# A change to a kernel

A Trainium2 kernel in raw Bass. Each change is traced through the code before it is run; then its result is given, and at the end why.

## The inputs

From the reference program:

~~~python
D_MODEL = 1024
BATCH = 1
SEQ = 256
DEPTH = 2
CHUNK = 64
EPS = 1e-6
F32 = jnp.float32
SC_WIDTH = 512
SC_KERNEL = 3
SSM_D_INNER = 1024
SSM_HEAD_DIM = 64
SSM_HEADS = SSM_D_INNER // SSM_HEAD_DIM
SSM_GROUPS = 4
SSM_STATE = 128
SSM_CONV = 4
SSM_CONV_DIM = SSM_D_INNER + 2 * SSM_GROUPS * SSM_STATE
GM_WIDTH = 512
GM_GROUPS = 4
GM_BLOCK = 128
GM_GROUP_DIM = GM_WIDTH // GM_GROUPS
POOL_WIDTH = 512
POOL_WINDOWS = (2, 4, 8, 16)
POOL_GROUP = POOL_WIDTH // len(POOL_WINDOWS)
N_BRANCH = 4
IN_A = 3 * SC_WIDTH
IN_B = SSM_D_INNER + SSM_CONV_DIM + SSM_HEADS
IN_C = 2 * GM_WIDTH
IN_D = POOL_WIDTH
IN_TOTAL = IN_A + IN_B + IN_C + IN_D
D_FF = 2816
N_EXPERTS = 8
TOP_K = 2
D_FF_EXPERT = 3584
N_DENSE = (DEPTH + 1) // 2
N_MOE = DEPTH // 2
kernel_name = "hybrid_parallel_gated_mixers_moe"
~~~

The reference program's inputs, by name, type and shape:

~~~text
x: float32 [1, 256, 1024]
norm1_g: float32 [2, 1024]
w_in: float32 [2, 1024, 6160]
w_gate: float32 [2, 1024, 4096]
sc_conv_w: float32 [2, 3, 512]
ssm_conv_w: float32 [2, 4, 2048]
ssm_conv_b: float32 [2, 2048]
ssm_dt_bias: float32 [2, 16]
ssm_a_log: float32 [2, 16]
ssm_d: float32 [2, 16]
ssm_norm_g: float32 [2, 1024]
gm_ln_g: float32 [2, 512]
gm_ln_b: float32 [2, 512]
gm_ws: float32 [2, 4, 128, 128]
gm_bias: float32 [2, 4, 128]
pool_map: float32 [2, 4, 128, 128]
pool_scale: float32 [2, 512]
w_br_a: float32 [2, 512, 1024]
w_br_b: float32 [2, 1024, 1024]
w_br_c: float32 [2, 512, 1024]
w_br_d: float32 [2, 512, 1024]
w_out: float32 [2, 1024, 1024]
norm2_g: float32 [2, 1024]
ffn_wg: float32 [1, 1024, 2816]
ffn_wu: float32 [1, 1024, 2816]
ffn_wd: float32 [1, 2816, 1024]
router_w: float32 [1, 1024, 8]
moe_wg: float32 [1, 8, 1024, 3584]
moe_wu: float32 [1, 8, 1024, 3584]
moe_wd: float32 [1, 8, 3584, 1024]
final_g: float32 [1024]
~~~

## The kernel

This version passes the check below. Parts that the changes do not touch are left out, as marked.

~~~python
from contextlib import ExitStack
import numpy as np
import concourse.bass as bass
from concourse import mybir
D = 1024
SEQ = 256
DEPTH = 2
P = 128
KT = D // P
TT = SEQ // P
UNIT = 2048
BLOCKS = UNIT // P
EPS = 1e-6
HEADS, HEAD_DIM, GROUPS = 16, 64, 4
SC_BLOCKS, XBC_BLOCKS, Z_BLOCKS = 4, 16, 8
D_FF, D_FFE, EXPERTS = 2816, 3584, 8
SC_K, SSM_K = 3, 4
FF_STEPS = D_FF // (2 * P)
CHUNK_F = 512
CHUNKS = D_FFE // CHUNK_F
ITEM_UNITS = 6 * CHUNKS
MAX_ITEMS = EXPERTS + (2 * SEQ) // (P + 1)
MIN_ITEMS = 2 * SEQ // P
RING = 3
AHEAD = 2
XBC, GU, GV, PD, A_H, A_B, A_C, ZB = 0, 16, 20, 24, 28, 32, 36, 40
N_PROJ = 48
IN_UNITS = N_PROJ // 2
EARLY = ("a", "c", "d")
EARLY_BLOCKS = len(EARLY) * (KT + 4)
EARLY_UNITS = KT * EARLY_BLOCKS // BLOCKS
B_UNITS = KT * KT // BLOCKS
OUT_UNITS = KT * KT // BLOCKS
U_EARLY = IN_UNITS
U_GB = U_EARLY + EARLY_UNITS
U_PB = U_GB + B_UNITS
U_OUT = U_PB + B_UNITS
MIX_UNITS = U_OUT + OUT_UNITS
FF_UNITS = 3 * FF_STEPS
RAW_E = 6
PLAN = (
    ("start", 1), ("dt_row", 1), ("conv0", 1), ("dt_in", 1), ("conv1", 1), ("dt_log", 1), ("conv2", 1), ("dt_out", 1), ("conv3", 2),
    ("xs_T", 1), ("xdt", 1), ("gelu", 1), ("mean", 1), ("var", 1), ("ln", 1), ("v_T", 1), ("spatial", 2), ("pool", 2),
    ("pool_out", 2), ("short", 2), ("z", 1), ("cb0", 1), ("cb1", 1),
    ("seg_in0", 1), ("seg0", 1), ("score0", 1), ("y0", 0), ("seg_in1", 1), ("seg1", 1), ("score1", 1), ("y1", 0),
    ("seg_in2", 1), ("seg2", 1), ("score2", 1), ("y2", 0), ("seg_in3", 1), ("seg3", 1), ("score3", 1), ("y3", 0),
    ("y_sq", 1), ("y_sum", 1), ("y_spread", 1), ("y_norm", 0))
def early_event(layer, e):
    ends = [EARLY_BLOCKS * (n // 2) + (len(EARLY) * KT if n % 2 == 0 else EARLY_BLOCKS) for n in range(2 * KT)]
    own = [n for n in ends if n % BLOCKS]
    return ends[e], (own.index(ends[e]) + 1 + len(own) * layer if ends[e] % BLOCKS else None)
def columns(*parts):
    at, out = 0, {}
    for name, n in parts:
        out[name] = (at, at + n)
        at += n
    return out, at
PAR, N_PAR = columns(
    ("norm1", KT), ("norm2", KT), ("sc_w", SC_K * SC_BLOCKS), ("ssm_w", SSM_K * XBC_BLOCKS),
    ("ssm_b", XBC_BLOCKS), ("dt_bias", HEADS), ("a_log", HEADS), ("d_skip", 8), ("norm_g", 8),
    ("ln_g", 4), ("ln_b", 4), ("pool_scale", 4), ("w_dt", KT * HEADS), ("ws", 4 * P),
    ("gm_bias", 4 * P), ("pool_map", 4 * P))
PAR_FIRST = PAR["ws"][0]
CON, N_CON = columns(
    ("ident", P), ("upto", P), ("ones", P), ("after", P), ("iota", P), ("inv_count", 64),
    ("experts", EXPERTS), ("items", MAX_ITEMS * EXPERTS), ("eps", 1), ("final", KT), ("router", KT * EXPERTS))
def trunk(nc, x_in, par_in, con_in, mix_w, ff_w, moe_w, out):
    f32, f32r, i32, u32 = mybir.dt.float32, mybir.dt.float32r, mybir.dt.int32, mybir.dt.uint32
    ACT, ALU, AX = mybir.ActivationFunctionType, mybir.AluOpType, mybir.AxisListType
    ds = bass.ds
    ctx = ExitStack()
    with ctx:
        def sb(name, shape, dt=f32):
            return ctx.enter_context(nc.sbuf_tensor(name, shape, dt))
        def sem(name):
            return ctx.enter_context(nc.semaphore(name))
# ... lines 77 to 80 left out
        with nc.sbuf_tensor("first_raw", [P, 2, UNIT], f32) as first_raw:
# ... lines 82 to 84 left out
        proj = sb("proj", [P, N_PROJ, SEQ])
        y_hi = sb("y_hi", [P, 12, SEQ], f32r)
        y_lo = sb("y_lo", [P, 12, SEQ], f32r)
        with nc.sbuf_tensor("tmp", [P, 16, SEQ], f32) as tmp:
# ... lines 89 to 93 left out
        scr = sb("scr", [P, 1024])
# ... lines 95 to 98 left out
        PS = ctx.enter_context(nc.psum_tensor("psum", [P, 8, 512], f32))
        def bank(b, n=1):
            return PS[:, b:b + n, :].rearrange("p b n -> p (b n)")
        def tiles(ap, n=SEQ):
            return ap.rearrange("p (t n) -> p t n", n=n)
        def flat(ap):
            return ap.rearrange("p t n -> p (t n)")
        def P_(name, i=0, n=None):
            a, b = PAR[name]
            return par[:, a + i:(b if n is None else a + i + n)]
        def C_(name, i=0, n=None):
            a, b = CON[name]
            return con[:, a + i:(b if n is None else a + i + n)]
        sq, h = proj[:, 24:32, :], proj[:, 32:40, :]
        xdt = flat(tmp[:, 0:8, :]).rearrange("p (t c) -> p t c", t=TT)
# ... lines 114 to 123 left out
        def gate_of(tile):
            at = 8 + 3 * (tile % 2)
            return tmp[:, at:at + 3, :]
# ... lines 127 to 136 left out
        def raw_e(v):
            if v in outside:
                return outside[v]
            n = v % RAW_E
            return raw[:, n, :] if n < RING else flat(proj[:, 8 * (n - RING):8 * (n - RING) + 8, :])
# ... lines 142 to 148 left out
        S = {n: sem(n) for n in (
# ... lines 150 to 160 left out
        PAIRS = KT // 2
        MOE_U = MIX_UNITS + FF_UNITS + MIX_UNITS
        def base_of(layer):
            return layer * (MIX_UNITS + FF_UNITS)
        def item_at(item):
            return 4 + item * ITEM_UNITS
        def last_split(layer, u):
            return layer == DEPTH - 1 and u + AHEAD >= MIX_UNITS
# ... lines 169 to 171 left out
            def load(src, first, j, i=0):
                u = first + j + RING * i
                sp.wait_ge(lo_done, u + 1)
                sp.dma_start(raw[:, (first + j) % RING, :], src).then_inc(raw_landed[(first + j) % RING], 16)
# ... lines 176 to 193 left out
            def load_first(v):
                landed = outside_landed[v] if v in outside else raw_e_landed[v % RAW_E]
                sp.dma_start(raw_e(v), moe_w[v, :, :]).then_inc(landed, 16)
# ... lines 197 to 212 left out
            def load_e(unit, v, after):
                sp.wait_ge(lo_done, RING + MOE_U + after + 1)
                sp.dma_start(raw_e(v), moe_w[ds(unit, 1), :, :].rearrange("a p n -> (a p) n")).then_inc(raw_e_landed[v % RAW_E], 16)
# ... lines 216 to 241 left out
        def _(act):
            A = nc.scalar.activation
            def split(first, j, i=0):
                slot = (first + j) % RING
                u = first + j + RING * i
                act.wait_ge(raw_landed[slot], 16 * ((first + j) // RING + i + 1))
                act.wait_ge(unit_used, u + 1)
                A(hi[:, slot, :], raw[:, slot, :], ACT.Copy).then_inc(hi_done, 1)
            def used(u):
                act.wait_ge(unit_used, RING + u + 1)
            def norm(n, parts=True):
                act.wait_ge(S["norm_sum"], n + 1)
                A(tiles(stat[:, 0:TT], 1), PS[:, 4:4 + TT, 0:1], ACT.Sqrt, bias=C_("eps"), scale=1.0 / D).then_inc(S["std_done"], 1)
                if parts:
                    for q in range(PAIRS):
                        act.wait_ge(S["h_done"], PAIRS * n + q + 1)
                        A(flat(h_hi[:, 2 * q:2 * q + 2, :]), flat(h[:, 2 * q:2 * q + 2, :]), ACT.Copy).then_inc(S["h_hi_done"], 1)
            def mixer_unit(layer, u):
# ... lines 260 to 262 left out
                if u < IN_UNITS:
                    used(b + u)
                    A(flat(proj[:, 2 * u:2 * u + 2, :]), bank(u % 4), ACT.Copy).then_inc(S["win_done"], 1)
                elif u < U_GB:
                    for tile in range(KT):
                        end, count = early_event(layer, 2 * tile)
                        if (end - 1) // BLOCKS == u - U_EARLY:
                            if count:
                                act.wait_ge(S["early_ps"], count)
                            else:
                                used(b + u)
                            if tile >= 2:
                                act.wait_ge(S["early_added"], KT * layer + tile - 1)
                            A(flat(gate_of(tile)), bank(0, 2)[:, 0:3 * SEQ], ACT.Sigmoid).then_inc(S["gate_done"], 1)
                elif u < U_PB:
                    q = u - U_GB
                    used(b + u)
                    if q == 0:
                        act.wait_ge(S["y_ps"], GROUPS * (layer + 1))
                    A(flat(gate_b[:, 2 * q:2 * q + 2, :]), bank(q), ACT.Sigmoid).then_inc(S["gate_b_done"], 1)
                elif u < U_OUT:
                    q = u - U_PB
                    act.wait_ge(S["merge_done"], PAIRS * layer + q + 1)
                    A(flat(h_hi[:, 2 * q:2 * q + 2, :]), flat(merged[:, 2 * q:2 * q + 2, :]), ACT.Copy).then_inc(S["m_hi"], 1)
            def stage(name, layer):
                kind, g = name.rstrip("0123"), int(name[-1]) if name[-1].isdigit() else 0
                if kind == "dt_row":
                    act.wait_ge(S["dt_sum"], layer + 1)
                    A(row[:], bank(6)[0:HEADS, 0:SEQ], ACT.Copy).then_inc(S["dt_row"], 1)
                elif kind == "dt_in":
                    act.wait_ge(par_loaded, 16 * (layer + 1))
                    act.wait_ge(S["a_sc"], layer + 1)
                    A(small[:, 0, 0, :], P_("a_log"), ACT.Exp).then_inc(S["a_exp"], 1)
                    A(small[:, 3, :, :], small[:, 2, :, :], ACT.Exp).then_inc(S["a_exp"], 1)
                elif kind == "dt_log":
                    act.wait_ge(S["dt_w"], layer + 1)
                    A(small[:, 5, :, :], small[:, 4, :, :], ACT.Ln).then_inc(S["dt_ln"], 1)
                elif kind == "conv":
                    for t in range(4 * g, 4 * g + 4):
                        act.wait_ge(S["conv_acc"], XBC_BLOCKS * layer + t + 1)
                        A(proj[:, XBC + t, :], scr[:, (t % 4) * SEQ:(t % 4 + 1) * SEQ], ACT.Silu, bias=P_("ssm_b", t, 1)).then_inc(S["conv_done"], 1)
                elif kind == "gelu":
                    act.wait_ge(S["win_done"], IN_UNITS * layer + 12)
                    A(flat(proj[:, GV:GV + 4, :]), flat(proj[:, GV:GV + 4, :]), ACT.Gelu_apprx_tanh).then_inc(S["gelu_done"], 1)
                    A(flat(proj[:, GU:GU + 4, :]), flat(proj[:, GU:GU + 4, :]), ACT.Gelu_apprx_tanh).then_inc(S["gelu_done"], 1)
                elif kind == "var":
                    act.wait_ge(S["var_sum"], layer + 1)
                    A(stat[:, 0:TT], bank(7)[:, 0:TT], ACT.Sqrt, bias=C_("eps"), scale=1.0 / 512).then_inc(S["v_std"], 1)
                elif kind == "v_T":
                    act.wait_ge(S["v_T"], layer + 1)
                    A(flat(tmp[:, 8:12, :]), bank(4, 2), ACT.Copy).then_inc(S["v_T_sb"], 1)
                elif kind == "spatial":
                    act.wait_ge(S["yc_f"], layer + 1)
                    A(flat(y_hi[:, 4:8, :]), flat(proj[:, GU:GU + 4, :]), ACT.Copy).then_inc(S["yc_hi"], 1)
                elif kind == "pool_out":
                    act.wait_ge(S["yd_f"], layer + 1)
                    A(flat(y_hi[:, 8:12, :]), flat(proj[:, PD:PD + 4, :]), ACT.Copy).then_inc(S["yd_hi"], 1)
                elif kind == "short":
                    act.wait_ge(S["ya_f"], layer + 1)
                    A(flat(y_hi[:, 0:4, :]), flat(proj[:, A_B:A_B + 4, :]), ACT.Copy).then_inc(S["ya_hi"], 1)
                elif kind == "z":
                    act.wait_ge(S["win_done"], IN_UNITS * (layer + 1))
                    A(flat(y_b), flat(y_b), ACT.Silu).then_inc(S["z_done"], 1)
                elif kind == "seg":
                    act.wait_ge(S["seg_done"], GROUPS * layer + g + 1)
                    if layer or g:
                        act.wait_ge(S["y_ps"], GROUPS * layer + g)
                    A(flat(dec0), bank(4, 2), ACT.Exp)
                    A(flat(dec1), bank(6), ACT.Exp).then_inc(S["dec_exp"], 1)
                elif kind == "y_sum":
                    act.wait_ge(S["yb_sum"], layer + 1)
                    A(stat[:], bank(4)[:, 0:2 * GROUPS], ACT.Sqrt, bias=C_("eps"), scale=1.0 / 256).then_inc(S["yb_std"], 1)
                elif kind == "y_norm":
                    for half in range(2):
                        act.wait_ge(S["yb_f"], 2 * layer + half + 1)
                        if half == 0:
                            act.wait_ge(S["early_added"], KT * (layer + 1))
                        A(flat(yb_hi[:, 4 * half:4 * half + 4, :]), flat(y_b[:, 4 * half:4 * half + 4, :]), ACT.Copy).then_inc(S["yb_hi"], 1)
            act.wait_ge(con_loaded, 16)
            for layer in range(DEPTH):
                norm(2 * layer)
                if layer == 0:
                    split(0, 0)
                    split(0, 1)
                u = 0
                for name, n in PLAN:
                    stage(name, layer)
                    for _ in range(n):
                        mixer_unit(layer, u)
                        u += 1
                for u in range(u, MIX_UNITS):
                    mixer_unit(layer, u)
                norm(2 * layer + 1, layer < DEPTH - 1)
                if layer == 0:
                    f0 = MIX_UNITS
                    split(f0, AHEAD)
                    used(f0)
                    A(ff_g, bank(4), ACT.Silu).then_inc(S["silu_done"], 1)
                    split(f0, 1 + AHEAD)
                    with act.Fori(0, FF_STEPS - 1) as i:
                        split(f0, 2 + AHEAD, i)
                        act.wait_ge(unit_used, RING + f0 + 2 + RING * i + 1)
                        act.wait_ge(S["mult_done"], i + 1)
                        A(ff_g, bank(4), ACT.Silu).then_inc(S["silu_done"], 1)
                        split(f0, 3 + AHEAD, i)
                        split(f0, 4 + AHEAD, i)
                    split(f0, FF_UNITS - 1 + AHEAD)
            def split_e(v, item=0):
                if v in outside:
                    act.wait_ge(outside_landed[v], 16)
                else:
                    slot = v % RAW_E
                    first = next(u for u in range(slot, v + 1, RAW_E) if u not in outside)
                    act.wait_ge(raw_e_landed[slot], 16 * ((v - first) // RAW_E + item * (ITEM_UNITS // RAW_E) + 1))
                act.wait_ge(unit_used, MOE_U + v + item * ITEM_UNITS + 1)
                A(hi[:, v % RING, :], raw_e(v), ACT.Copy).then_inc(hi_done, 1)
            def gathered(item):
                act.wait_ge(S["gather_ps"], 2 * item + 1)
                A(flat(xg_hi), bank(2, 2), ACT.Copy).then_inc(S["xg_hi_done"], 1)
# ... lines 382 to 440 left out
        def _(dve):
            V = nc.vector
            dve_n = [0]
            def link(ins):
                dve_n[0] += 1
                ins.then_inc(dve_order, 1)
                dve.wait_ge(dve_order, dve_n[0])
            def split(first, j, i=0):
                slot = (first + j) % RING
                dve.wait_ge(hi_done, first + j + RING * i + 1)
                V.tensor_tensor(lo[:, slot, :], raw[:, slot, :], hi[:, slot, :].bitcast(f32), ALU.subtract).then_inc(lo_done, 1)
            def rest(out_, whole, hi_part, signal):
                V.tensor_tensor(out_, whole, hi_part.bitcast(f32), ALU.subtract).then_inc(signal, 1)
            def squares(q):
                V.tensor_tensor(flat(sq[:, 2 * q:2 * q + 2, :]), flat(x[:, 2 * q:2 * q + 2, :]), flat(x[:, 2 * q:2 * q + 2, :]), ALU.mult)\
                    .then_inc(S["sq_done"], 1)
            def norm(n, gain):
                dve.wait_ge(S["std_done"], n + 1)
                link(V.reciprocal(stat[:, 0:TT], stat[:, 0:TT]))
                for t in range(TT):
                    last = V.tensor_scalar(diag[:, t * P:(t + 1) * P], C_("ident"), stat[:, t:t + 1], None, ALU.mult)
                last.then_inc(S["diag_done"], 1)
                dve.wait_ge(S["rstd_ps"], n + 1)
                def lows(q):
                    dve.wait_ge(S["h_hi_done"], PAIRS * n + q + 1)
                    rest(flat(h_lo[:, 2 * q:2 * q + 2, :]), flat(h[:, 2 * q:2 * q + 2, :]), flat(h_hi[:, 2 * q:2 * q + 2, :]), S["h_lo_done"])
                for q in range(PAIRS):
                    for k in (2 * q, 2 * q + 1):
                        last = V.scalar_tensor_tensor(h[:, k, :], x[:, k, :], gain[:, k:k + 1], bank(7)[:, 0:SEQ], ALU.mult, ALU.mult)
                    last.then_inc(S["final_done" if n == 2 * DEPTH else "h_done"], 1)
                    if q and n < 2 * DEPTH - 1:
                        lows(q - 1)
                if n < 2 * DEPTH - 1:
                    lows(PAIRS - 1)
            def merged_low(layer, q):
                dve.wait_ge(S["m_hi"], PAIRS * layer + q + 1)
                rest(flat(h_lo[:, 2 * q:2 * q + 2, :]), flat(merged[:, 2 * q:2 * q + 2, :]), flat(h_hi[:, 2 * q:2 * q + 2, :]), S["m_lo"])
# ... lines 478 to 502 left out
                    if q:
                        merged_low(layer, q - 1)
                    if q == PAIRS - 1:
                        merged_low(layer, q)
                elif u >= U_OUT:
                    q = u - U_OUT
                    dve.wait_ge(unit_used, RING + b + u + 1)
                    added(q)
            def added(q):
                link(V.tensor_tensor(flat(x[:, 2 * q:2 * q + 2, :]), flat(x[:, 2 * q:2 * q + 2, :]), bank(q), ALU.add))
                squares(q)
            def stage(name, layer):
                kind, g = name.rstrip("0123"), int(name[-1]) if name[-1].isdigit() else 0
                if kind == "dt_in":
                    dve.wait_ge(S["dt_raw"], layer + 1)
                    raw_dt = bank(6)[:, SEQ:SEQ + TT * HEADS].rearrange("p (t n) -> p t n", t=TT)
                    for t in range(TT):
                        last = V.tensor_tensor(small[:, 1, t, :], raw_dt[:, t, :], P_("dt_bias"), ALU.add)
                    link(last)
                    link(V.tensor_scalar(small[:, 2], small[:, 1], -1.0, None, ALU.mult))
                    V.tensor_tensor(small[:, 2], small[:, 2], small[:, 1], ALU.min).then_inc(S["a_sc"], 1)
                    dve.wait_ge(par_rest_loaded, 16 * (layer + 1))
                    for n in range(4):
                        last = V.tensor_tensor(P_("ws", n * P, P), P_("ws", n * P, P), C_("upto"), ALU.mult)
                    last.then_inc(S["ws_masked"], 1)
                elif kind == "dt_log":
                    dve.wait_ge(S["a_exp"], 2 * layer + 2)
                    V.tensor_scalar(small[:, 4], small[:, 3], 1.0, None, ALU.add).then_inc(S["dt_w"], 1)
                    dve.wait_ge(S["dt_w"], layer + 1)
                    link(V.scalar_tensor_tensor(small[:, 8], small[:, 4], -1.0, small[:, 3], ALU.add, ALU.subtract))
                    link(V.reciprocal(small[:, 9], small[:, 4]))
                    link(V.tensor_tensor(small[:, 8], small[:, 8], small[:, 9], ALU.mult))
                elif kind == "dt_out":
                    dve.wait_ge(S["dt_ln"], layer + 1)
                    link(V.tensor_tensor(small[:, 5], small[:, 5], small[:, 8], ALU.subtract))
                    link(V.scalar_tensor_tensor(small[:, 6], small[:, 1], 0.0, small[:, 5], ALU.max, ALU.add))
                    for t in range(TT):
                        last = V.scalar_tensor_tensor(small[:, 7, t, :], small[:, 6, t, :], -1.0, small[:, 0, 0, :], ALU.mult, ALU.mult)
                    link(last)
                elif kind == "conv":
                    dve.wait_ge(S["win_done"], IN_UNITS * layer + 2 * g + 2)
                    if g:
                        dve.wait_ge(S["conv_done"], XBC_BLOCKS * layer + 4 * g)
                    accs, raws = tiles(scr[:]), proj[:, XBC + 4 * g:XBC + 4 * g + 4, :]
                    for t in range(4):
                        last = V.tensor_scalar(accs[:, t, :], raws[:, t, :], P_("ssm_w", 3 * XBC_BLOCKS + 4 * g + t, 1), None, ALU.mult)
                    link(last)
                    for tap in (2, 1, 0):
                        s = SSM_K - 1 - tap
                        for t in range(4):
                            last = V.scalar_tensor_tensor(accs[:, t, s:], raws[:, t, :SEQ - s], P_("ssm_w", tap * XBC_BLOCKS + 4 * g + t, 1),
                                                          accs[:, t, s:], ALU.mult, ALU.add)
                            if tap == 0:
                                last.then_inc(S["conv_acc"], 1)
                        if tap:
                            link(last)
                elif kind == "xdt":
                    for t in range(TT):
                        dve.wait_ge(S["xs_T"], TT * layer + t + 1)
                        V.tensor_tensor(xdt[:, t, :].rearrange("p (h n) -> p h n", h=HEADS),
                                        bank(6 - 2 * t, 2).rearrange("p (h n) -> p h n", h=HEADS),
                                        small[:, 6, t, :].rearrange("p (h n) -> p h n", n=1).broadcast_to([P, HEADS, HEAD_DIM]),
                                        ALU.mult).then_inc(S["xdt_done"], 1)
                elif kind == "mean":
                    dve.wait_ge(S["mean_sum"], layer + 1)
                    link(V.tensor_scalar(v_mean, bank(7)[:, 0:SEQ], 1.0 / 512, None, ALU.mult))
# ... lines 569 to 571 left out
                    V.tensor_tensor(flat(v_sq), flat(v_), flat(v_), ALU.mult).then_inc(S["dev_sq"], 1)
                elif kind == "var":
                    dve.wait_ge(S["v_std"], layer + 1)
                    link(V.reciprocal(stat[:, 0:TT], stat[:, 0:TT]))
# ... lines 576 to 596 left out
                elif kind == "pool":
                    dve.wait_ge(S["win_done"], IN_UNITS * layer + PD // 2 + 2)
                    s_a, s_b = tmp[:, 12:16, :], v_
                    src, dst = pd, s_a
# ... lines 601 to 609 left out
                elif kind == "pool_out":
                    dve.wait_ge(S["pool_out"], layer + 1)
                    for t in range(4):
                        last = V.tensor_scalar(pd[:, t, :], tiles(bank(4, 2))[:, t, :], P_("pool_scale", t, 1), None, ALU.mult)
                    last.then_inc(S["yd_f"], 1)
                    dve.wait_ge(S["yd_hi"], layer + 1)
                    rest(flat(y_lo[:, 8:12, :]), flat(pd), flat(y_hi[:, 8:12, :]), S["yd_lo"])
                elif kind == "short":
                    dve.wait_ge(S["win_done"], IN_UNITS * layer + A_C // 2 + 2)
                    a_h, a_b, a_c = (proj[:, n:n + 4, :] for n in (A_H, A_B, A_C))
                    link(V.tensor_tensor(flat(a_h), flat(a_h), flat(a_c), ALU.mult))
                    for t in range(SC_BLOCKS):
                        last = V.tensor_scalar(a_c[:, t, :], a_h[:, t, :], P_("sc_w", 2 * SC_BLOCKS + t, 1), None, ALU.mult)
                    link(last)
                    for tap in (1, 0):
                        s = SC_K - 1 - tap
                        for t in range(SC_BLOCKS):
                            last = V.scalar_tensor_tensor(a_c[:, t, s:], a_h[:, t, :SEQ - s], P_("sc_w", tap * SC_BLOCKS + t, 1),
                                                          a_c[:, t, s:], ALU.mult, ALU.add)
                        link(last)
                    V.tensor_tensor(flat(a_b), flat(a_b), flat(a_c), ALU.mult).then_inc(S["ya_f"], 1)
                    dve.wait_ge(S["ya_hi"], layer + 1)
                    rest(flat(y_lo[:, 0:4, :]), flat(a_b), flat(y_hi[:, 0:4, :]), S["ya_lo"])
                elif kind == "cb":
                    for n in (2 * g, 2 * g + 1):
                        dve.wait_ge(S["cb_ps"], GROUPS * layer + n + 1)
                        ps = bank(6 + n % 2)
                        V.tensor_tensor(cb[:, n, 0:P], ps[:, 0:P], C_("upto"), ALU.mult)
                        V.tensor_copy(cb[:, n, P:2 * P], ps[:, P:2 * P])
                        V.tensor_tensor(cb[:, n, 2 * P:], ps[:, 2 * P:3 * P], C_("upto"), ALU.mult).then_inc(S["cb_done"], 1)
                elif kind == "seg_in":
                    up_and_ones = C_("upto", 0, 2 * P)
                    for n in range(4):
                        head = 4 * g + n
                        V.tensor_scalar(seg_in0[:, n, :], up_and_ones, small[:, 7, 0, head:head + 1], None, ALU.mult)
                        last = V.tensor_scalar(seg_in1[:, n, :], C_("upto"), small[:, 7, 1, head:head + 1], None, ALU.mult)
                    last.then_inc(S["seg_in"], 1)
# ... lines 647 to 665 left out
                elif kind == "y_sum":
                    dve.wait_ge(S["yb_std"], layer + 1)
                    link(V.reciprocal(stat[:], stat[:]))
                    n = 2 * GROUPS
                    V.tensor_tensor(tiles(scr[:], P), C_("ident").rearrange("p (a n) -> p a n", a=1).broadcast_to([P, n, P]),
                                    tiles(stat[:], 1).broadcast_to([P, n, P]), ALU.mult).then_inc(S["yb_diag"], 1)
                elif kind == "y_norm":
                    dve.wait_ge(S["yb_rstd"], layer + 1)
                    for c in range(8):
                        last = V.scalar_tensor_tensor(y_b[:, c, :], y_b[:, c, :], P_("norm_g", c, 1),
                                                      bank(4, 2)[:, (c // 2) * SEQ:(c // 2 + 1) * SEQ], ALU.mult, ALU.mult)
                        if c % 4 == 3:
                            last.then_inc(S["yb_f"], 1)
                    for half in range(2):
                        four = slice(4 * half, 4 * half + 4)
                        dve.wait_ge(S["yb_hi"], 2 * layer + half + 1)
                        rest(flat(yb_lo[:, four, :]), flat(y_b[:, four, :]), flat(yb_hi[:, four, :]), S["yb_lo"])
            u_, v_, pd = (proj[:, n:n + 4, :] for n in (GU, GV, PD))
            dve.sem_inc(lo_done, RING)
            for layer in range(DEPTH):
                if layer == 0:
                    for q in range(PAIRS):
                        dve.wait_ge(x_loaded[q // 2], 16)
                        squares(q)
                dve.wait_ge(con_loaded, 16)
                dve.wait_ge(par_loaded, 16 * (layer + 1))
                norm(2 * layer, P_("norm1"))
                if layer == 0:
                    split(0, 0)
                    split(0, 1)
                u = 0
                for name, n in PLAN:
                    stage(name, layer)
                    for _ in range(n):
                        mixer_unit(layer, u)
                        u += 1
                for u in range(u, MIX_UNITS):
                    mixer_unit(layer, u)
                norm(2 * layer + 1, P_("norm2"))
                if layer == 0:
                    f0 = MIX_UNITS
                    V.memset(bank(0, 4), 0.0).then_inc(S["acc_zero"], 1)
                    def hidden(i):
                        V.tensor_tensor(ff_h, ff_g, bank(5), ALU.mult).then_inc(S["mult_done"], 1)
                        dve.wait_ge(S["mult_done"], i + 1)
                        V.tensor_copy(flat(hid_hi), ff_h).then_inc(S["hid_done"], 1)
                        dve.wait_ge(S["hid_done"], 2 * i + 1)
                        rest(flat(hid_lo), ff_h, flat(hid_hi), S["hid_done"])
                    split(f0, AHEAD)
                    split(f0, 1 + AHEAD)
                    dve.wait_ge(S["silu_done"], 1)
                    dve.wait_ge(unit_used, RING + f0 + 2)
# ... lines 718 to 728 left out
            NT = EXPERTS
            at = [0]
            def table(*shape):
                n = int(np.prod(shape))
                ap = route[:, at[0]:at[0] + n]
                at[0] += n
                return ap.rearrange("p (a b) -> p a b", a=shape[0]) if len(shape) == 2 else ap
# ... lines 736 to 744 left out
            def split_e(v, item=0):
                dve.wait_ge(hi_done, MOE_U + v + item * ITEM_UNITS + 1)
                V.tensor_tensor(lo[:, v % RING, :], raw_e(v), hi[:, v % RING, :].bitcast(f32), ALU.subtract).then_inc(lo_done, 1)
# ... lines 748 to 776 left out
            def picks(item):
                for t in range(TT):
                    last = V.tensor_scalar(pick[:, t, :], C_("iota"), item_slot[:, t, ds(item, 1)], None, ALU.is_equal)
                last.then_inc(S["pick_done"], 1)
            def gathered(item):
                dve.wait_ge(S["gather_ps"], 2 * item + 2)
                V.tensor_copy(flat(xg_lo[:, 4:8, :]), bank(4))
                V.tensor_copy(flat(xg_lo[:, 0:4, :]), bank(7)).then_inc(S["xg_lo_done"], 1)
            def add_half(item, n, b=2):
                dve.wait_ge(S["scatter_ps"], 2 * item + n + 1)
                four = slice(4 * n, 4 * n + 4)
                V.tensor_tensor(flat(x[:, four, :]), flat(x[:, four, :]), bank(b, 2), ALU.add).then_inc(S["item_added"], 1)
            def gated(item, c):
                dve.wait_ge(S["esilu_done"], item * CHUNKS + c + 1)
                V.tensor_tensor(ff_h, ff_g, bank(5), ALU.mult).then_inc(S["eh_done"], 1)
# ... lines 792 to 882 left out
        def _(pe):
            def mm(o, a, b_, start, stop, **k):
                return nc.tensor.matmul(o, a, b_, start=start, stop=stop, skip_group_check=True, **k)
            def product(o, slot, blk, a_hi, a_lo, start, stop):
                w = slice(blk * P, (blk + 1) * P)
                mm(o, hi[:, slot, w], a_hi, start, False)
                mm(o, hi[:, slot, w], a_lo, False, False)
                return mm(o, lo[:, slot, w], a_hi, False, stop)
            def tile_pair(b_out, first, j, ready=None):
                for t in range(2):
                    for k in range(KT):
                        if ready and t == 0 and k % 2 == 0:
                            pe.wait_ge(ready[0], ready[1] + k // 2 + 1)
                        last = product(bank(b_out)[:, t * SEQ:(t + 1) * SEQ], (first + j) % RING, KT * t + k,
                                       h_hi[:, k, :], h_lo[:, k, :], k == 0, k == KT - 1)
                last.then_inc(unit_used, 1)
            def split_is(u):
                pe.wait_ge(lo_done, RING + u + 1)
            def norm_part(n, q):
                pe.wait_ge(S["sq_done"], PAIRS * n + q + 1)
                for k in (2 * q, 2 * q + 1):
                    for t in range(TT):
                        last = mm(bank(4 + t)[:, 0:1], sq[:, k, t * P:(t + 1) * P], C_("ones", 0, 1), k == 0, k == KT - 1)
                if q == PAIRS - 1:
                    last.then_inc(S["norm_sum"], 1)
                    pe.wait_ge(S["diag_done"], n + 1)
                    mm(bank(7)[:, 0:SEQ], C_("ones"), diag, True, True).then_inc(S["rstd_ps"], 1)
            def early_unit(layer, u):
# ... lines 911 to 915 left out
                for blk in range(BLOCKS * (u - U_EARLY), BLOCKS * (u - U_EARLY + 1)):
                    tile, n = blk // EARLY_BLOCKS, blk % EARLY_BLOCKS
                    if n < len(EARLY) * KT:
                        if n == 0 and tile == 0:
                            pe.wait_ge(S["win_done"], IN_UNITS * (layer + 1))
                        elif n == 0:
                            pe.wait_ge(S["gate_done"], KT * layer + tile)
# ... lines 923 to 939 left out
            def mixer_unit(layer, u):
                b = base_of(layer)
                split_is(b + u)
                if u < IN_UNITS:
                    n = IN_UNITS * layer + u
                    if n >= 4:
                        pe.wait_ge(S["win_done"], n - 3)
                    tile_pair(u % 4, b, u, (S["h_lo_done"], 2 * PAIRS * layer) if u == 0 else None)
                elif u < U_GB:
# ... lines 949 to 954 left out
                elif u < U_OUT:
# ... lines 956 to 960 left out
                            last = product(bank(4 + q)[:, t * SEQ:(t + 1) * SEQ], (b + u) % RING, KT * t + k,
                                           yb_hi[:, k, :], yb_lo[:, k, :], k == 0, k == KT - 1)
                    last.then_inc(unit_used, 1)
                else:
                    q = u - U_OUT
                    tile_pair(q, b, u, (S["m_lo"], PAIRS * layer) if q == 0 else None)
                    if q >= 2:
                        norm_part(2 * layer + 1, q - 2)
                    if q == OUT_UNITS - 1:
                        norm_part(2 * layer + 1, 2)
                        norm_part(2 * layer + 1, 3)
            def stage(name, layer):
                kind, g = name.rstrip("0123"), int(name[-1]) if name[-1].isdigit() else 0
                if kind == "dt_row":
                    pe.wait_ge(S["h_done"], 2 * PAIRS * layer + PAIRS)
                    w_dt = P_("w_dt").rearrange("p (k n) -> p k n", k=KT)
                    for k in range(KT):
                        last = mm(bank(6)[0:HEADS, 0:SEQ], w_dt[:, k, :], h[:, k, :], k == 0, k == KT - 1)
                    last.then_inc(S["dt_sum"], 1)
                elif kind == "dt_in":
                    pe.wait_ge(S["dt_row"], layer + 1)
                    for t in range(TT):
                        last = nc.tensor.transpose(bank(6)[:, SEQ + t * HEADS:SEQ + (t + 1) * HEADS], row[:, t * P:(t + 1) * P],
                                                   C_("ident")[0:HEADS, 0:HEADS])
                    last.then_inc(S["dt_raw"], 1)
                elif kind == "xs_T":
                    pe.wait_ge(S["conv_done"], XBC_BLOCKS * layer + 8)
                    pe.wait_ge(S["a_sc"], layer + 1)
                    for t in range(TT):
                        for c in range(8):
                            last = nc.tensor.transpose(bank(6 - 2 * t + c // 4)[:, (c % 4) * P:(c % 4 + 1) * P],
                                                       proj[:, XBC + c, t * P:(t + 1) * P], C_("ident"))
                        last.then_inc(S["xs_T"], 1)
                elif kind == "mean":
                    pe.wait_ge(S["gelu_done"], 2 * layer + 1)
                    pe.wait_ge(S["xdt_done"], TT * (layer + 1))
# ... lines 997 to 1008 left out
                elif kind == "v_T":
                    pe.wait_ge(S["v_norm"], layer + 1)
                    for t in range(TT):
                        for n in range(4):
                            last = nc.tensor.transpose(bank(4 + t)[:, n * P:(n + 1) * P], v_[:, n, t * P:(t + 1) * P], C_("ident"))
                    last.then_inc(S["v_T"], 1)
                elif kind == "spatial":
                    pe.wait_ge(S["v_T_sb"], layer + 1)
# ... lines 1017 to 1022 left out
                elif kind == "pool_out":
                    pe.wait_ge(S["pooled"], 4 * (layer + 1))
                    for n in range(4):
                        last = mm(bank(4 + n // 2)[:, (n % 2) * SEQ:(n % 2 + 1) * SEQ], P_("pool_map", n * P, P), pooled[:, n, :], True, True)
                    last.then_inc(S["pool_out"], 1)
                elif kind == "cb":
                    pe.wait_ge(S["conv_done"], XBC_BLOCKS * (layer + 1))
                    if g == 0:
                        pe.wait_ge(S["yc_f"], layer + 1)
# ... lines 1032 to 1084 left out
                    def down(j, i=0):
                        for f in range(2):
                            for m in range(KT):
                                last = product(bank(m // 2)[:, (m % 2) * SEQ:(m % 2 + 1) * SEQ], (f0 + j) % RING, f * KT + m,
                                               hid_hi[:, f, :], hid_lo[:, f, :], False, False)
                        last.then_inc(unit_used, 1)
# ... lines 1091 to 1113 left out
            def tokens(t):
                for k in range(KT):
                    last = nc.tensor.transpose(bank(4 * t + k // 4)[:, (k % 4) * P:(k % 4 + 1) * P], h[:, k, t * P:(t + 1) * P], C_("ident"))
                last.then_inc(S["tok_ps"], 1)
# ... lines 1118 to 1128 left out
            def split_e_is(v, item):
                pe.wait_ge(lo_done, RING + MOE_U + v + item * ITEM_UNITS + 1)
            def up(o, v, half, item=0):
                split_e_is(v, item)
                for k in range(4):
                    w, kk = slice(k * CHUNK_F, (k + 1) * CHUNK_F), 4 * half + k
                    mm(o, xg_hi[:, kk, :], hi[:, v % RING, w], kk == 0, False)
                    mm(o, xg_hi[:, kk, :], lo[:, v % RING, w], False, False)
                    last = mm(o, xg_lo[:, kk, :], hi[:, v % RING, w], False, kk == KT - 1)
                last.then_inc(unit_used, 1)
            def down(v, half, item):
                split_e_is(v, item)
                for f in range(2):
                    for n in range(2):
                        w = slice(f * D + n * 512, f * D + (n + 1) * 512)
                        mm(bank(n), hT_hi[:, 2 * half + f, :], hi[:, v % RING, w], False, False)
                        mm(bank(n), hT_hi[:, 2 * half + f, :], lo[:, v % RING, w], False, False)
                        last = mm(bank(n), hT_lo[:, 2 * half + f, :], hi[:, v % RING, w], False, False)
                last.then_inc(unit_used, 1)
            def gather_tiles(part, half, b):
                tok = (tok_hi, tok_lo)[part]
                for k in range(4 * half, 4 * half + 4):
                    o = bank(b)[:, (k % 4) * P:(k % 4 + 1) * P]
                    mm(o, tok[:, 0, k * P:(k + 1) * P], pick[:, 0, :], True, False)
                    last = mm(o, tok[:, 1, k * P:(k + 1) * P], pick[:, 1, :], False, True)
                return last
            def gather(item):
                pe.wait_ge(S["pick_done"], item + 1)
                for part in range(2):
                    for half in range(2):
                        last = gather_tiles(part, half, ((2, 3), (7, 4))[part][half])
                    last.then_inc(S["gather_ps"], 1)
            def scatter(item, n, b=2):
                for m in range(4):
                    k = 4 * n + m
                    last = mm(bank(b + m // 2)[:, (m % 2) * SEQ:(m % 2 + 1) * SEQ], y_sb[:, k * P:(k + 1) * P], pickT, True, True)
                last.then_inc(S["scatter_ps"], 1)
# ... lines 1166 to 1229 left out
def blocks_of(w):
    k, n = w.shape
    return w.reshape(k // P, P, n // P, P).transpose(0, 2, 1, 3)
def units_of(blocks):
    a = np.asarray(blocks).reshape(-1, BLOCKS, P, P)
    return a.transpose(0, 2, 1, 3).reshape(-1, P, UNIT)
def by_output(w):
    return blocks_of(w).transpose(1, 0, 2, 3).reshape(-1, P, P)
def per_channel(v):
    return v.reshape(-1, P).T
# ... lines 1240 to 1252 left out
def dense_units(q):
    g, u = (by_output(q[n][0]).reshape(-1, BLOCKS, P, P) for n in ("ffn_wg", "ffn_wu"))
    d = blocks_of(q["ffn_wd"][0]).reshape(-1, BLOCKS, P, P)
    seq = [g[0], u[0]]
    for f in range(FF_STEPS - 1):
        seq += [g[f + 1], d[f], u[f + 1]]
    return units_of(np.concatenate(seq + [d[-1]]))
def expert_units(q):
    def up(w):
        return w.reshape(EXPERTS, 2, 4, P, CHUNKS, CHUNK_F).transpose(0, 4, 1, 3, 2, 5).reshape(EXPERTS, CHUNKS, 2, P, UNIT)
    g, u = up(q["moe_wg"][0]), up(q["moe_wu"][0])
    d = q["moe_wd"][0].reshape(EXPERTS, CHUNKS, 2, 2, P, D).transpose(0, 1, 2, 4, 3, 5).reshape(EXPERTS, CHUNKS, 2, P, UNIT)
    out = np.empty((EXPERTS, ITEM_UNITS, P, UNIT), np.float32)
    out[:, 0:2], out[:, 2:4] = g[:, 0], u[:, 0]
    for c in range(CHUNKS - 1):
        at = 4 + 6 * c
        out[:, at:at + 2], out[:, at + 2:at + 4], out[:, at + 4:at + 6] = g[:, c + 1], u[:, c + 1], d[:, c]
    out[:, ITEM_UNITS - 2:] = d[:, CHUNKS - 1]
    return out.reshape(-1, P, UNIT)
def params(q, layer):
    def rows(v):
        return np.broadcast_to(v.reshape(1, -1), (P, v.size))
    w_dt = q["w_in"][layer][:, 3 * 512 + 3072:3 * 512 + 3072 + HEADS].reshape(KT, P, HEADS).transpose(1, 0, 2).reshape(P, -1)
    parts = [per_channel(q["norm1_g"][layer]), per_channel(q["norm2_g"][layer]), per_channel(q["sc_conv_w"][layer]),
             per_channel(q["ssm_conv_w"][layer]), per_channel(q["ssm_conv_b"][layer]), rows(q["ssm_dt_bias"][layer]),
             rows(q["ssm_a_log"][layer]), per_channel(np.repeat(q["ssm_d"][layer], HEAD_DIM)), per_channel(q["ssm_norm_g"][layer]),
             per_channel(q["gm_ln_g"][layer]), per_channel(q["gm_ln_b"][layer]), per_channel(q["pool_scale"][layer]), w_dt,
             q["gm_ws"][layer].transpose(2, 0, 1).reshape(P, -1), rows(q["gm_bias"][layer]),
             q["pool_map"][layer].transpose(1, 0, 2).reshape(P, -1)]
    return np.concatenate(parts, 1)
def constants(q):
    r = np.arange(P)
    f = lambda a: np.asarray(a, np.float32)
    inv = np.stack([1.0 / np.minimum(np.arange(1, 17), w) for w in (2, 4, 8, 16)])
    wide = lambda a: np.broadcast_to(f(a).reshape(1, -1), (P, np.size(a)))
    parts = [f(np.eye(P)), f(r[:, None] <= r[None, :]), f(np.ones((P, P))), f(r[:, None] > r[None, :]), wide(r), wide(inv),
             wide(np.arange(EXPERTS)), wide(np.repeat(np.arange(MAX_ITEMS), EXPERTS)), wide([EPS]), per_channel(q["final_g"]),
             q["router_w"][0].reshape(KT, P, EXPERTS).transpose(1, 0, 2).reshape(P, -1)]
    return np.concatenate(parts, 1)
def kernel(**inputs):
# ... lines 1293 to 1305 left out
    aps = [nc.dram_tensor(k, a.shape, mybir.dt.from_np(a.dtype), kind="ExternalInput").ap() for k, a in arrays.items()]
    out = nc.dram_tensor("out", (P, KT, SEQ), mybir.dt.float32, kind="ExternalOutput").ap()
# ... lines 1308 to 1311 left out
~~~

## The check

Each version is built for the chip and then run in the instruction-level simulator with its race detector on. The run must end, and the outputs must be finite and agree with the reference within bounds. A version can fail by a data race, a semaphore race, a deadlock, NaN or inf, wrong values, a read of memory that it has not written, or a refusal by the build. The simulator fills memory that was never written with NaN and refuses most reads of bytes that still belong to an earlier tile.

## Change 1, to the kernel above

~~~diff
--- before.py
+++ after.py
@@ -39,9 +39,9 @@
 FF_UNITS = 3 * FF_STEPS
 RAW_E = 6
 PLAN = (
-    ("start", 1), ("dt_row", 1), ("conv0", 1), ("dt_in", 1), ("conv1", 1), ("dt_log", 1), ("conv2", 1), ("dt_out", 1), ("conv3", 2),
-    ("xs_T", 1), ("xdt", 1), ("gelu", 1), ("mean", 1), ("var", 1), ("ln", 1), ("v_T", 1), ("spatial", 2), ("pool", 2),
-    ("pool_out", 2), ("short", 2), ("z", 1), ("cb0", 1), ("cb1", 1),
+    ("dt_row", 1), ("conv0", 1), ("dt_in", 1), ("conv1", 1), ("dt_log", 0), ("conv2", 1), ("dt_out", 1), ("conv3", 1),
+    ("conv4", 1), ("xs_T", 1), ("xdt", 1), ("conv5", 1), ("conv6", 1), ("gelu", 1), ("conv7", 1), ("mean", 1), ("var", 1),
+    ("ln", 1), ("v_T", 1), ("spatial", 2), ("short", 2), ("pool", 1), ("pool_out", 1), ("z", 1), ("cb0", 1), ("cb1", 1),
     ("seg_in0", 1), ("seg0", 1), ("score0", 1), ("y0", 0), ("seg_in1", 1), ("seg1", 1), ("score1", 1), ("y1", 0),
     ("seg_in2", 1), ("seg2", 1), ("score2", 1), ("y2", 0), ("seg_in3", 1), ("seg3", 1), ("score3", 1), ("y3", 0),
     ("y_sq", 1), ("y_sum", 1), ("y_spread", 1), ("y_norm", 0))
@@ -298,7 +298,7 @@
                     act.wait_ge(S["dt_w"], layer + 1)
                     A(small[:, 5, :, :], small[:, 4, :, :], ACT.Ln).then_inc(S["dt_ln"], 1)
                 elif kind == "conv":
-                    for t in range(4 * g, 4 * g + 4):
+                    for t in (2 * g, 2 * g + 1):
                         act.wait_ge(S["conv_acc"], XBC_BLOCKS * layer + t + 1)
                         A(proj[:, XBC + t, :], scr[:, (t % 4) * SEQ:(t % 4 + 1) * SEQ], ACT.Silu, bias=P_("ssm_b", t, 1)).then_inc(S["conv_done"], 1)
                 elif kind == "gelu":
@@ -340,9 +340,10 @@
                         A(flat(yb_hi[:, 4 * half:4 * half + 4, :]), flat(y_b[:, 4 * half:4 * half + 4, :]), ACT.Copy).then_inc(S["yb_hi"], 1)
             act.wait_ge(con_loaded, 16)
             for layer in range(DEPTH):
+                if layer == 0:
+                    split(0, 0)
                 norm(2 * layer)
                 if layer == 0:
-                    split(0, 0)
                     split(0, 1)
                 u = 0
                 for name, n in PLAN:
@@ -540,17 +541,17 @@
                         last = V.scalar_tensor_tensor(small[:, 7, t, :], small[:, 6, t, :], -1.0, small[:, 0, 0, :], ALU.mult, ALU.mult)
                     link(last)
                 elif kind == "conv":
-                    dve.wait_ge(S["win_done"], IN_UNITS * layer + 2 * g + 2)
-                    if g:
-                        dve.wait_ge(S["conv_done"], XBC_BLOCKS * layer + 4 * g)
-                    accs, raws = tiles(scr[:]), proj[:, XBC + 4 * g:XBC + 4 * g + 4, :]
-                    for t in range(4):
-                        last = V.tensor_scalar(accs[:, t, :], raws[:, t, :], P_("ssm_w", 3 * XBC_BLOCKS + 4 * g + t, 1), None, ALU.mult)
+                    dve.wait_ge(S["win_done"], IN_UNITS * layer + g + 1)
+                    if g > 1:
+                        dve.wait_ge(S["conv_done"], XBC_BLOCKS * layer + 2 * (g - 1))
+                    accs, raws = tiles(scr[:, 512 * (g % 2):512 * (g % 2) + 512]), proj[:, XBC + 2 * g:XBC + 2 * g + 2, :]
+                    for t in range(2):
+                        last = V.tensor_scalar(accs[:, t, :], raws[:, t, :], P_("ssm_w", 3 * XBC_BLOCKS + 2 * g + t, 1), None, ALU.mult)
                     link(last)
                     for tap in (2, 1, 0):
                         s = SSM_K - 1 - tap
-                        for t in range(4):
-                            last = V.scalar_tensor_tensor(accs[:, t, s:], raws[:, t, :SEQ - s], P_("ssm_w", tap * XBC_BLOCKS + 4 * g + t, 1),
+                        for t in range(2):
+                            last = V.scalar_tensor_tensor(accs[:, t, s:], raws[:, t, :SEQ - s], P_("ssm_w", tap * XBC_BLOCKS + 2 * g + t, 1),
                                                           accs[:, t, s:], ALU.mult, ALU.add)
                             if tap == 0:
                                 last.then_inc(S["conv_acc"], 1)
@@ -687,11 +688,11 @@
                     for q in range(PAIRS):
                         dve.wait_ge(x_loaded[q // 2], 16)
                         squares(q)
+                    split(0, 0)
                 dve.wait_ge(con_loaded, 16)
                 dve.wait_ge(par_loaded, 16 * (layer + 1))
                 norm(2 * layer, P_("norm1"))
                 if layer == 0:
-                    split(0, 0)
                     split(0, 1)
                 u = 0
                 for name, n in PLAN:
~~~

### Trace

1. The diff in order.
   - `PLAN`: "start" goes. Conv stages become conv0 to conv7. "dt_log" carries 0 units, "short" moves ahead of "pool", conv5 to conv7 move past "xs_T"/"xdt", and conv7 past "gelu" too.
   - ACT `conv`: two blocks, `t in (2 * g, 2 * g + 1)`; touches `scr`, `proj`, `conv_acc`, `conv_done`.
   - ACT start: `split(0, 0)` moves before `norm(0)`; touches `raw`, `hi`, `hi_done`, `unit_used`.
   - DVE `conv`: two blocks in one half of `scr`, with new thresholds on `win_done` and `conv_done`.
   - DVE start: `split(0, 0)` moves after the squares and before `con_loaded`.

2. Unit counts. IN_UNITS=24, EARLY_UNITS=8*36/16=18, U_GB=42, MIX_UNITS=54. In the new plan the units issued before each stage are: conv0 1, conv1 3, conv2 4, conv3 6, conv4 7, xs_T 8, xdt 9, conv5 10, conv6 11, gelu 12, conv7 13, mean 14, spatial 18, short 20, pool 22, pool_out 23, z 24, cb0 25, seg_in0 27, y_sq 39, y_norm 42. The old plan totals 43, the new one 42. `for u in range(u, MIX_UNITS)` issues the remainder, so no unit is lost.

3. Does any `win_done` wait ask for a unit that ACT issues only later? Conv g waits `IN_UNITS * layer + g + 1`: 1, 2, 3, 4, 5, 6, 7, 8 against 1, 3, 4, 6, 7, 10, 11, 13 issued. Gelu needs 12 and has 12. Short needs 36//2+2=20 and has 20. Pool needs 14 and has 22. ACT's z needs 24 and has 24. Each is met by copies that precede the stage on ACT; three of them meet it exactly.

4. Halves of `scr`. DVE uses `scr[:, 512 * (g % 2):...+512]`; ACT reads `(t % 4) * SEQ`. g=0: t=0,1, columns 0 to 511. g=1: t=2,3, columns 512 to 1023. g=4: t=8,9, columns 0 to 511. g=7: t=14,15, columns 512 to 1023. Both sides agree, and each `accs` has two 256-column tiles.

5. Can DVE overwrite a half that ACT still reads? For g=2 the wait is 16*layer+2, the two Silus of conv0. For g=4 it is 6, covering conv2's blocks 4 and 5. For g=7 it is 12, covering conv5's blocks 10 and 11. g=0 and g=1 have no such wait. In layer 0 nothing used `scr` earlier through conv. In layer 1 ACT's conv reads are long past, and the printed later user, the y_sum diagonal, is released by `yb_rstd`, awaited on DVE in y_norm. The threshold fits a two-deep ring.

6. Same-engine hazards on DVE. The Trainium skill's Vector page warns that a same-engine read after write needs a semaphore. The first multiply is followed by `link(last)`, and taps 2 and 1 end in `link(last)`. Tap 0 signals each tile through `conv_acc`; the next conv writes the other half. Over g=0..7 `conv_acc` gains 16 a layer, as XBC_BLOCKS expects. ACT writes `proj[:, XBC + t, :]` only after that tile's tap 0, so the raw input has been read.

7. Consumers of the convolved blocks. PE's xs_T waits `XBC_BLOCKS * layer + 8`; conv0 to conv3 supply eight before it in ACT order. It reads blocks 0 to 7 only, while conv5 to conv7 write 10 to 15. Cb waits all 16, after conv7. DVE's xdt needs `small[:, 6]`, linked in dt_out, still earlier. No gap here.

8. Does conv7 collide with the mean stage, now that gelu precedes it? `gelu_done` no longer proves conv7's Silus done, and `v_mean`/`v_sq` are defined in left-out lines, possibly in `scr`. Between them on both engines stands unit 13. Unit 15's split follows conv7 on ACT, a strict FIFO engine by the Trainium skill's PSUM page. DVE's matching split waits `hi_done` before its low part. Its call sits in the omitted mixer_unit lines, but AHEAD=2 and PE's lo requirement place it there. That supplies the ordering even if the names alias `scr`.

9. First stage now dt_row. PE waits `h_done` for all four pairs, multiplies into bank 6, and only then runs unit 0. `h_done` comes from DVE's norm, whose low parts wait only on ACT's `h_hi_done`, and ACT issues those before dt_row. No cycle. Bank 6 in layer 1: its layer-0 products were consumed on ACT or DVE before the norm that yields `h_done`. ACT's `dt_sum` wait also protects h before unit 16 overwrites block 32.

10. The early `split(0, 0)`. ACT waits `raw_landed[0]` and `unit_used >= 1`. SP's first load waits `lo_done >= 1`, met by `dve.sem_inc(lo_done, RING)`. The RING bias of `unit_used` is in left-out PE lines; `used` adds RING, so it exists. DVE does the squares first, so PE can form `norm_sum` without needing this split, then DVE waits for ACT's `hi_done`. ACT's norm is behind that split and depends on nothing later. `hi_done` order remains 0, then 1.

11. Short before pool. Short touches A_H, A_B, A_C, `y_hi[:, 0:4]` and `y_lo[:, 0:4]`; pool touches PD, `tmp[:, 12:16]`, `v_` and `pooled`: disjoint. Bank use by pool_out (4, 5) keeps its order against spatial and cb. Gate writes to `tmp[:, 8:14]` start at unit 25 (end 24, (24-1)//16=1), which ACT reaches after its `yc_f` and `yd_f` waits. Whether the reload of `ws`/`pool_map` for layer 1 keys on `ya_f` is left out.

12. The y_norm boundary. ACT waits `early_added >= KT * (layer + 1)`. Tile 7 ends at block 288=18*16, in unit 41, and y_spread now carries exactly unit 41. Previously unit 42 also ran first. DVE's y_norm waits on `yb_hi`, so an add deferred to unit 42 would stall both. The event arithmetic assigns it to unit 41; the DVE lines that add are left out.

13. Early units against their operands. Unit 24 now follows z, later than before, so all three branches are staged before PE starts them. Dt_log with 0 units only moves unit positions; its `dt_w`, `a_exp` and `dt_ln` chain is unchanged.

14. Weighing. No printed line gives a fault. The riskiest new access is the two-block reuse of `scr`, closed by `dve.wait_ge(S["conv_done"], XBC_BLOCKS * layer + 2 * (g - 1))`. Residual risk lies in the exact unit-41 boundary and omitted reload waits. The forecast is a pass.

Verdict before the run: it passes the check (chance of passing: 80 in 100).

### Result

The version deadlocked.

~~~text
DeadlockException: Deadlock detected!
simulate(): machine quiescent with 18 timeline(s) still parked — deadlock:
  core 0 I-1027: parked on SemWait { wait: SyncWait { sync_type: semaphore, id: 183, ant_name: Some("early_ps"), wait_mode: sem_ge_imm, wait_value: Some(1), wait_reg: None }, receive_overhead_ns: 8 }
  core 0 I-11771: parked on SemWait { wait: SyncWait { sync_type: semaphore, id: 96, ant_name: Some("barrier_Pool_Activation_PE_DVE_SP_gather"), wait_mode: sem_ge_imm, wait_value: Some(4), wait_reg: None }, receive_overhead_ns: 8 }
  core 0 I-11774: parked on SemWait { wait: SyncWait { sync_type: semaphore, id: 110, ant_name: Some("lo_done"), wait_mode: sem_ge_reg, wait_value: None, wait_reg: Some("SP_tmp_70") }, receive_overhead_ns: 0 }
  core 0 I-2403: parked on SemWait { wait: SyncWait { sync_type: semaphore, id: 158, ant_name: Some("cb_ps"), wait_mode: sem_ge_imm, wait_value: Some(1), wait_reg: None }, receive_overhead_ns: 7 }
[cut]
~~~

## Trying a fix

Among the shown waits are `early_ps` at 1 on ACT and `cb_ps` at 1 on DVE; PE's own entry is cut. `early_event(0, 0)` ends at block 24 with count 1, in unit 25. The changed `PLAN` puts 25 units before "cb0", so unit 25 follows that stage; before the change 26 preceded it. DVE in "cb0" needs PE's first product there, and ACT needs PE's unit 25, which PE reaches only after "cb0". PE's printed waits there, `conv_done` at 16 and `yc_f` at 1, are met. Likely a left-out PE wait in "cb0" rests on ACT's or DVE's part of unit 25, such as `gate_done`. A repair must put unit 25 before "cb0". A second unit under "z" does so, leaves the executed prefix alone, and restores 43 units before "y_norm".

~~~diff
--- before.py
+++ after.py
@@ -42,5 +42,5 @@
     ("dt_row", 1), ("conv0", 1), ("dt_in", 1), ("conv1", 1), ("dt_log", 0), ("conv2", 1), ("dt_out", 1), ("conv3", 1),
     ("conv4", 1), ("xs_T", 1), ("xdt", 1), ("conv5", 1), ("conv6", 1), ("gelu", 1), ("conv7", 1), ("mean", 1), ("var", 1),
-    ("ln", 1), ("v_T", 1), ("spatial", 2), ("short", 2), ("pool", 1), ("pool_out", 1), ("z", 1), ("cb0", 1), ("cb1", 1),
+    ("ln", 1), ("v_T", 1), ("spatial", 2), ("short", 2), ("pool", 1), ("pool_out", 1), ("z", 2), ("cb0", 1), ("cb1", 1),
     ("seg_in0", 1), ("seg0", 1), ("score0", 1), ("y0", 0), ("seg_in1", 1), ("seg1", 1), ("score1", 1), ("y1", 0),
     ("seg_in2", 1), ("seg2", 1), ("score2", 1), ("y2", 0), ("seg_in3", 1), ("seg3", 1), ("score3", 1), ("y3", 0),
~~~

Unit 25 now runs on every engine before "cb0", so ACT's wait for `early_ps` no longer stands across that stage. From "cb0" to "y_norm" each stage again has the unit number of the passing version, with 43 units in all. The remaining risk is that PE's blocked wait, cut from the message, has another source, or that the moved convolutions hide a race later. The match with the old positions makes a pass more likely than not. Chance of passing: 70 in 100.

The patched version deadlocked.

~~~text
DeadlockException: Deadlock detected!
simulate(): machine quiescent with 14 timeline(s) still parked — deadlock:
  Core 0: ACT waits for PE, PE waits for ACT.
  The program has branches, so an instruction said to be still to come may never run.
  Core 0: ACT is stuck at I-1033 (Activation, kernel.py:249): unit_used (Sem111) is 29 and must be >= 30. PE I-5459 (Matmult, kernel.py:886) would add 1, but comes 52 instructions after I-5405, where PE is stuck; 171 more instructions would add to it.
  Core 0: PE is stuck at I-5405 
~~~

### A second try, on top of the first

The first cause was wrong. With unit 25 ahead of "cb0", ACT only moves on to `split(0, 29)`, which wants `unit_used` at 30, RING + 27. At 29 PE has finished units 0 to 25; it waits for ACT 52 instructions before the end of unit 26, likely in "cb0". The message is cut before PE's semaphore. There PE needs `conv_done` at 16, but `name.rstrip("0123")` leaves "conv4" to "conv7" whole, so they match no `kind == "conv"`. ACT and DVE skip them alike: four stages of two blocks give 8. That is enough for "xs_T", not for "cb0". The change's new names in `PLAN` set it off. The parser must strip 4 to 7 too; all three printed copies are mended. The second "z" unit stays, to keep the passing version's later positions.

~~~diff
--- before.py
+++ after.py
@@ -286,5 +286,5 @@
                     A(flat(h_hi[:, 2 * q:2 * q + 2, :]), flat(merged[:, 2 * q:2 * q + 2, :]), ACT.Copy).then_inc(S["m_hi"], 1)
             def stage(name, layer):
-                kind, g = name.rstrip("0123"), int(name[-1]) if name[-1].isdigit() else 0
+                kind, g = name.rstrip("01234567"), int(name[-1]) if name[-1].isdigit() else 0
                 if kind == "dt_row":
                     act.wait_ge(S["dt_sum"], layer + 1)
@@ -514,5 +514,5 @@
                 squares(q)
             def stage(name, layer):
-                kind, g = name.rstrip("0123"), int(name[-1]) if name[-1].isdigit() else 0
+                kind, g = name.rstrip("01234567"), int(name[-1]) if name[-1].isdigit() else 0
                 if kind == "dt_in":
                     dve.wait_ge(S["dt_raw"], layer + 1)
@@ -972,5 +972,5 @@
                         norm_part(2 * layer + 1, 3)
             def stage(name, layer):
-                kind, g = name.rstrip("0123"), int(name[-1]) if name[-1].isdigit() else 0
+                kind, g = name.rstrip("01234567"), int(name[-1]) if name[-1].isdigit() else 0
                 if kind == "dt_row":
                     pe.wait_ge(S["h_done"], 2 * PAIRS * layer + PAIRS)
~~~

Eight stages of two blocks now bring `conv_acc` and `conv_done` to 16 a layer, so "cb0" can start. No other stage name ends in 4 to 7, so nothing else parses differently. The new risk is that "conv4" to "conv7" run for the first time: their reuse of `scr` halves waits for the Silus two stages back, and unit 13's split orders "conv7" before "mean". Left-out aliases and reload waits remain, so a pass is likely but not sure. Chance of passing: 83 in 100.

The patched version passed the check.

The pass confirms the `rstrip` repair, which cures the fault; the patched version was not run on a chip. The first try guessed at left-out PE lines, and its "`conv_done` at 16 and `yc_f` at 1, are met" is false for `conv_done`, which stood at 8. Its "A repair must put unit 25 before "cb0"" rested on that. The kept second unit under "z" gives up the change's place for unit 25; no run shows that it is needed. The second try's claim that unit 13's split orders "conv7" before "mean" rests on left-out lines of `mixer_unit`.

## Why change 1 failed

The rule comes from Python: `rstrip` strips only the characters it is given, and a kind that no branch names emits nothing and raises no error. Before the change every numbered stage ended in 0 to 3, which protected the parse. As far as the printed lines show, PE's copy only keeps the parsing alike: no PE conv branch is printed. A chip would hang too: no instruction that ACT can reach raises `conv_done` above 8.

The trace in hindsight. Step 6 is the decisive error: "Over g=0..7 `conv_acc` gains 16 a layer". It assumed that `conv4` to `conv7` reach the conv branch. Step 7 repeats it ("Cb waits all 16, after conv7"), so its "No gap here" is false. Steps 3, 4 and 5 work through waits and `scr` halves for g=4 and g=7 that the failing version did not emit. Step 8 reasons about conv7's Silus in the same way. Step 14's "No printed line gives a fault" is false, since the `rstrip("0123")` line is printed. Step 3 also miscounts, without bearing on the fault: its "three of them meet it exactly" leaves out conv0, which waits for 1 with 1 issued, so four do.

No step tested how a stage name becomes `kind` and `g`, though that line is printed for ACT, DVE and PE.

Step 2's unit counts recount correctly, since units are issued whether or not the stage matches. That is why `win_done` looked complete while `conv_done` was short by eight. Step 14 took its residual risk from the unit-41 boundary and omitted waits. The patched version restores the old unit positions from "cb0" on, so its pass does not test that boundary with 42 units.

To carry over. When a change adds numbered stage names that a string parse dispatches, run the parse on each new name and confirm that a branch matches and that `g` is right, then recount the semaphore totals from the branches that really run.
